# A change to a kernel

A Trainium2 kernel in raw Bass. Each change is traced through the code before it is run; then its result is given, and at the end why.

## The inputs

From the reference program:

~~~python
D_MODEL = 1024
BATCH = 1
SEQ = 256
DEPTH = 2
N_EVEN = (DEPTH + 1) // 2
N_ODD = DEPTH // 2
EPS = 1e-6
ATTN_WIDTH = D_MODEL // 2
CONV_WIDTH = D_MODEL // 2
DA_HEADS = 4
DA_HEAD_DIM = ATTN_WIDTH // (2 * DA_HEADS)
DA_V_DIM = 2 * DA_HEAD_DIM
Q_BLOCK = 128
CONV_KERNEL = 31
CONV_GROUPS = 8
AB_IN_WIDTH = 3 * ATTN_WIDTH + 2 * CONV_WIDTH
HGRN_HEADS = 8
HGRN_KDIM = D_MODEL // HGRN_HEADS
HGRN_VDIM = D_MODEL // HGRN_HEADS
HGRN_CHUNK = 32
HGRN_IN_WIDTH = 4 * D_MODEL
FFN_DENSE = 2816
N_EXPERTS = 8
TOP_K = 2
FFN_EXPERT = 3584
kernel_name = 'hybrid_diffattn_conformer_hgrn2_moe'
_drawn_inputs = setup_inputs
def setup_inputs(seed: int = 0) -> dict:
    key = jax.random.key(seed)
    ks = jax.random.split(key, 22)
    def normal(k, shape, scale):
        return jax.random.normal(k, shape, jnp.float32) * scale
    def gain(k, shape):
        return 1.0 + normal(k, shape, 0.02)
    return {
        'x': normal(ks[0], (BATCH, SEQ, D_MODEL), 1.0),
        'mix_norm': gain(ks[1], (DEPTH, D_MODEL)),
        'ffn_norm': gain(ks[2], (DEPTH, D_MODEL)),
        'ab_w_in': normal(ks[3], (N_EVEN, D_MODEL, AB_IN_WIDTH), D_MODEL ** -0.5),
        'ab_w_out': normal(ks[4], (N_EVEN, ATTN_WIDTH + CONV_WIDTH, D_MODEL), (ATTN_WIDTH + CONV_WIDTH) ** -0.5),
        'da_q_gain': gain(ks[5], (N_EVEN, DA_HEAD_DIM)),
        'da_k_gain': gain(ks[6], (N_EVEN, DA_HEAD_DIM)),
        'da_lambda': normal(ks[7], (N_EVEN, 4, DA_HEAD_DIM), 0.1),
        'da_subln': gain(ks[8], (N_EVEN, DA_V_DIM)),
        'conv_dw': normal(ks[9], (N_EVEN, CONV_KERNEL, CONV_WIDTH), CONV_KERNEL ** -0.5),
        'conv_dw_bias': normal(ks[10], (N_EVEN, CONV_WIDTH), 0.01),
        'conv_gn_gain': gain(ks[11], (N_EVEN, CONV_WIDTH)),
        'conv_gn_bias': normal(ks[12], (N_EVEN, CONV_WIDTH), 0.01),
        'hgrn_w_in': normal(ks[13], (N_ODD, D_MODEL, HGRN_IN_WIDTH), D_MODEL ** -0.5),
        'hgrn_lb_logits': normal(ks[14], (N_ODD, HGRN_HEADS * HGRN_KDIM), 0.5),
        'hgrn_norm': gain(ks[15], (N_ODD, D_MODEL)),
        'hgrn_w_out': normal(ks[16], (N_ODD, D_MODEL, D_MODEL), D_MODEL ** -0.5),
        'ffn_w_in': normal(ks[17], (N_EVEN, D_MODEL, 2 * FFN_DENSE), D_MODEL ** -0.5),
        'ffn_w_out': normal(ks[18], (N_EVEN, FFN_DENSE, D_MODEL), FFN_DENSE ** -0.5),
        'moe_router': normal(ks[19], (N_ODD, D_MODEL, N_EXPERTS), D_MODEL ** -0.5),
        'moe_w_in': normal(ks[20], (N_ODD, N_EXPERTS, D_MODEL, 2 * FFN_EXPERT), D_MODEL ** -0.5),
        'moe_w_out': normal(ks[21], (N_ODD, N_EXPERTS, FFN_EXPERT, D_MODEL), FFN_EXPERT ** -0.5),
    }
def setup_inputs(seed=0):
    import zlib
    import numpy as np
    out = dict(_drawn_inputs(seed))
    spreads = {}
    factors = {'da_k_gain': 9.224,
     'conv_dw_bias': 3.763,
     'conv_gn_gain': 13.393,
     'conv_gn_bias': 26.574,
     'hgrn_norm': 28.762,
     'da_subln': 6.353,
     'ffn_norm': 6.685}
    for name, (base, spread) in spreads.items():
        noise = np.random.default_rng([zlib.crc32(name.encode()), seed]).standard_normal(out[name].shape)
        drawn = base * np.exp(spread * noise) if base else spread * noise
        out[name] = __import__('jax').numpy.asarray(drawn.astype(out[name].dtype))
    for name, factor in factors.items():
        out[name] = (out[name] * factor).astype(out[name].dtype)
    return out
~~~

## The kernel

This version passes the check below. Parts that the changes do not touch are left out, as marked.

~~~python
import math
from contextlib import ExitStack
import concourse.bass as bass
from concourse import mybir
ALU = mybir.AluOpType
ACT = mybir.ActivationFunctionType
AX = mybir.AxisListType
F32 = mybir.dt.float32
F32R = mybir.dt.float32r
BF16 = mybir.dt.bfloat16
I8 = mybir.dt.int8
I32 = mybir.dt.int32
P = 128
T = 256
TT = T // P
D = 1024
KC = D // P
UC = 256
UNIT = KC * UC
OC = UNIT // D
R = 6
S = 3
# ... lines 23 to 27 left out
HH = 8
# ... lines 29 to 32 left out
U_AB_IN, N_AB_IN = 0, 10
U_AB_OUT, N_OUT = 10, 4
U_FFN = 14
FFN_STEPS = 11
U_HG_IN, N_HG_IN = U_FFN + 3 * FFN_STEPS, 16
U_HG_OUT = U_HG_IN + N_HG_IN
U_MOE = U_HG_OUT + N_OUT
# ... lines 40 to 45 left out
AB_ORDER = [1536, 2048, 1792, 2304, 0, 256, 512, 768, 1024, 1280]
HG_ORDER = [1024 + 256 * i for i in range(4)] + [256 * i for i in range(4)] \
    + [3072 + 256 * i for i in range(3)] + [2048 + 256 * i for i in range(4)] + [3072 + 256 * 3]
C_MIX, C_FFN, C_HN, C_LB, C_DWB, C_GG, C_GB, C_SUB, C_QG, C_KG = 0, 16, 32, 40, 48, 52, 56, 60, 61, 62
# ... lines 50 to 54 left out
GROUPS = PAIRS * (HH // 2) * TT
def build(nc, A, out):
    with ExitStack() as ctx:
        def sb(name, shape, dt=F32):
            return ctx.enter_context(nc.sbuf_tensor(name, shape, dt))
        def sem(name):
            return ctx.enter_context(nc.semaphore(name))
        bank = ctx.enter_context(nc.psum_tensor("bank", [P, 8, 512], F32))
# ... lines 63 to 68 left out
        h_h = sb("h_h", [P, KC, T], F32R)
        h_l = sb("h_l", [P, KC, T], F32R)
# ... lines 71 to 75 left out
        earlier = sb("earlier", [P, TT, NE, NE], I8)
# ... lines 77 to 80 left out
        eps = sb("eps", [P, 1])
# ... lines 82 to 86 left out
        warm = sb("warm", [P, 16])
        ident_h = sb("ident_h", [P, P], BF16)
        sb("spare", [P, 16])
        def phase(items):
            made = []
            with ExitStack() as inner:
                for n, shape, dt in items:
                    made.append(inner.enter_context(nc.sbuf_tensor(n, shape, dt)))
            return made
        (diag_b, ident_b, mask_b, conv_y, sig, q_raw, sq, rs, q_t, k_t, v_n,
         p_0, p_1, w_t, conv_in, lam, smx, nmx, ssum, rsum, par_rows, dw_rows, lam_rows, lam_prod) = phase([
            ("diag_b", [P, 2 * PE_TAPS - 16, P], F32), ("ident_b", [P, P], BF16), ("mask_b", [P, P], BF16),
            ("conv_y", [P, 4, T], F32),
            ("sig", [P, 512], F32), ("q_raw", [P, 4, 512], F32), ("sq", [P, 2, 512], F32), ("rs", [P, 2, 512], F32),
            ("q_t", [P, 2, HEADS, T], F32), ("k_t", [P, HEADS, T], F32), ("v_n", [P, TT, 512], F32),
            ("p_0", [P, 2, HEADS, P], F32), ("p_1", [P, 2, HEADS, T], F32), ("w_t", [P, HEADS, 384], F32),
            ("conv_in", [P, 4, TAPS - 1 + T], F32), ("lam", [P, 8], F32),
# ... lines 104 to 108 left out
        key_t, qry_t, val_n, lf_h, lf_l, att, dq, dk, decay, span, lmask, lb = phase([
            ("key_t", [P, HH, T], F32), ("qry_t", [P, HH, T], F32), ("val_n", [P, TT, D], F32),
            ("lf_h", [P, TT, D], F32R), ("lf_l", [P, TT, D], F32R), ("att", [P, HH, 3, P], F32),
            ("dq", [P, 2, 512], F32), ("dk", [P, 2, 512], F32), ("decay", [P, 2, 512], F32), ("span", [P, 5, 2, P], F32R),
            ("lmask", [P, 7, P], I8), ("lb", [P, 5, HH], F32)])
        (gain_row, x_g, x_b, sel, scat, hs_h, hs_l, m_silu, m_act, ma_h, ma_l, y_h, y_l,
         logit_t, logit, pick, above, chosen, rank, comb) = phase([
            ("gain_row", [P, D], F32), ("x_g", [P, TT, D], F32), ("x_b", [P, 3, TT, D], BF16),
            ("sel", [P, 2, TT, P], BF16), ("scat", [P, T], F32R),
            ("hs_h", [P, 2, KC, P], F32R), ("hs_l", [P, 2, KC, P], F32R), ("m_silu", [P, MC], F32), ("m_act", [P, MC], F32),
            ("ma_h", [P, 2, MC], F32R), ("ma_l", [P, 2, MC], F32R), ("y_h", [P, D], F32R), ("y_l", [P, D], F32R),
# ... lines 120 to 125 stand in the diff
        def qk_inv_of(i):
            return rs[:, i, :] if i < 2 else p_0[:, i - 2, :, :].rearrange("p h t -> p (h t)")
        gate_t = xn[:].rearrange("p a (b t) -> p (a b) t", t=T)
        def o_sqs(j):
            return key_t[:, 2 * j:2 * j + 2, :].rearrange("p a t -> p (a t)")
        def o_inv(j):
            return qry_t[:, 2 * j:2 * j + 2, :].rearrange("p a t -> p (a t)")
        def o_nrm(j):
            return (dq, dk)[j // 2][:, j % 2, :]
        log_f = att[:, :, 0:2, :].rearrange("p h a t -> p h (a t)")
        w_in = [sem(f"w_in{i}") for i in range(R)]
# ... lines 137 to 141 left out
        const, dve_const = sem("const"), sem("dve_const")
        n_sq, n_eps, n_rms, n_rs, n_xn, n_t, n_high, n_low = (
            sem(f"n_{k}") for k in "sq eps rms rs xn t high low".split())
# ... lines 145 to 152 left out
        hg_ev, hg_d, hg_ln, hg_t, hg_h, hg_l, hg_gg, hg_z = (sem(f"hg_{k}") for k in "ev d ln t h l gg z".split())
        hd, hd_cp, sp_d, sp_e, sp_m, sp_k, sp_s, sp_c0, sp_c1 = (sem(k) for k in "hd hd_cp sp_d sp_e sp_m sp_k sp_s sp_c0 sp_c1".split())
        o_o, o_sq, o_ms, o_ln, o_rs, o_n, o_g, o_h, o_l = (sem(f"o_{k}") for k in "o sq ms ln rs n g h l".split())
# ... lines 156 to 160 left out
        n_const = {}
# ... lines 162 to 165 left out
        ab_in, ab_out = in_cols(A["ab_w_in"][0]), out_rows(A["ab_w_out"][0])
        ffn_in, ffn_out = in_cols(A["ffn_w_in"][0]), out_rows(A["ffn_w_out"][0])
        hg_in, hg_out = in_cols(A["hgrn_w_in"][0]), out_rows(A["hgrn_w_out"][0])
        FFN_UP = FFN_STEPS * UC
        MOE_UP = MOE_STEPS * MC
        def as_in(t, slot):
# ... lines 172 to 202 left out
        def load(sp, u0, view, src, rounds=0):
            if u0 >= R:
                wait_split(sp, u0 - R, rounds)
            sp.dma_start(view(raw, u0 % R), src).then_inc(w_in[u0 % R], 16)
        def split_high(act, u0, rounds=0):
            act.wait_ge(w_in[u0 % R], 16 * (u0 // R + 1) + 16 * rounds)
            if u0 >= S:
                act.wait_ge(w_used, u0 - S + 1 + R * rounds)
            act.activation(w_h[:, u0 % S, :], raw[:, u0 % R, :], ACT.Copy).then_inc(w_high, 1)
        def split_low(eng, u0, rounds=0):
            eng.wait_ge(w_high, u0 + 1 + R * rounds)
            eng.tensor_tensor(w_l[:, u0 % S, :], raw[:, u0 % R, :], w_h[:, u0 % S, :],
                              ALU.subtract).then_inc(w_low, 1)
        block = ctx.enter_context(nc.Block())
        def param_rows(eng, done, *rows):
            for src, at in rows:
# ... lines 219 to 221 left out
        def _(pool):
            made = [0]
            def step(ins):
                made[0] += 1
                ins.then_inc(const, 1)
                pool.wait_ge(const, made[0])
            def select(view, pattern, base, cm, op=ALU.is_ge, fill=0.0):
                step(pool.affine_select(out=view, in_=view, compare_op=op, fill=fill, base=base, pattern=pattern,
                                        channel_multiplier=cm))
            step(pool.memset(ident[:], 0.0))
            select(ident[:], [[-1, P]], 0, 1, ALU.not_equal, 1.0)
# ... lines 233 to 238 stand in the diff
                pool.dma_start(router[:], A["moe_router"][0].rearrange("(c p) e -> p c e", p=P)).then_inc(rout_in, 16)
            step(pool.memset(ones_b[:], 1.0))
            step(pool.memset(mean_all[:], 1.0 / P))
            step(pool.memset(mean_64[:], 1.0 / HD))
            select(mean_64[:, 0:HD], [[0, HD]], HD - 1, -1)
            select(mean_64[:, HD:P], [[0, HD]], -HD, 1)
            step(pool.memset(ident_b[:], 0.0))
# ... lines 246 to 253 stand in the diff
            step(pool.memset(before_b[:], 1.0))
            select(before_b[:], [[1, P]], -1, -1)
            step(pool.memset(earlier[:], 1))
            select(earlier[:], [[0, TT], [1, NE], [-1, NE]], -1, 0)
            for r in range(2):
                step(pool.iota(slot_no[:, r, :], pattern=[[1, P]], base=CAP * r + 1, channel_multiplier=0,
                               allow_small_or_imprecise_dtypes=True))
                if CAP < P:
                    step(pool.memset(slot_no[:, r, CAP:P], -5.0))
            step(pool.iota(expert_no[:], pattern=[[-1, NE]], base=NE, channel_multiplier=0,
                           allow_small_or_imprecise_dtypes=True))
            n_const["early"] = made[0]
# ... lines 266 to 273 left out
            for n, h in enumerate(LEVELS):
                nb = P // (2 * h)
                for view in ([span[:, n // 2, n % 2, :]] if n < 6 else [span[:, 3, 0, :], span[:, 4, 0, :]]):
                    v = view.rearrange("p (b s r) -> p b s r", s=2, r=h)
                    select(v[:, :, 1, :], [[-2 * h, nb], [0, h]], -h, 1)
                    select(v[:, :, 1, :], [[2 * h, nb], [1, h]], h, -1)
                    select(v[:, :, 0, :], [[-2 * h, nb], [-1, h]], -1, 1)
                    select(v[:, :, 0, :], [[2 * h, nb], [0, h]], h - 1, -1)
                v = lmask[:, n, :].rearrange("p (b s r) -> p b s r", s=2, r=h)
                step(pool.memset(v[:, :, 1, :], 1))
                select(v[:, :, 1, :], [[-2 * h, nb], [0, h]], 0, 1)
                select(v[:, :, 1, :], [[2 * h, nb], [0, h]], h - 1, -1)
            select(span[:, 3, 1, :], [[-1, P]], -1, 1)
            select(span[:, 4, 1, :], [[1, P]], 0, -1)
            n_const["all"] = made[0]
            def gate_gain(heads):
                for h in heads:
                    pool.tensor_scalar(gate_t[:, h, :], gate_t[:, h, :], par[:, C_HN + h:C_HN + h + 1], None,
                                       ALU.mult).then_inc(hg_gg, 1)
            pool.wait_ge(hg_ev, 15)
            gate_gain(range(HH - 2))
# ... lines 295 to 304 left out
                        h = LEVELS[2 * p + li]
                        ins = pool.tensor_tensor(half_of(level_of(dk, g, li), h, 0), half_of(k, h, 0),
                                                 half_of(level_of(decay, g, li), h, 0), ALU.mult)
                    elif tt == 0:
                        ins = pool.tensor_tensor(level_of(dk, g, li), k, level_of(decay, g, li), ALU.mult)
                ins.then_inc(sp_k, 1)
            pool.wait_ge(hg_ev, 20)
            gate_gain((HH - 2, HH - 1))
            pool.wait_ge(o_ms, 4)
            pool.dma_start(gain_row[:], A["ffn_norm"][1:2, :].to_broadcast([P, D])).then_inc(gain_in, 16)
        @block.sync
# ... lines 316 to 326 stand in the diff
            def ffn_ab(u0, step, rounds=0):
                load(sp, u0, as_in, ffn_in[:, :, bass.ds(step * UC, UC)], rounds)
                load(sp, u0 + 1, as_in, ffn_in[:, :, bass.ds(step * UC + FFN_UP, UC)], rounds)
            ffn_ab(U_FFN, 0)
            ffn_ab(U_FFN + 2, 1)
            load(sp, U_FFN + 4, as_out, ffn_out[0])
            with sp.Fori(0, 4) as j:
                for k in (0, 1):
                    u0 = U_FFN + 5 + 3 * k
                    ffn_ab(u0, j * 2 + (2 + k), j)
                    load(sp, u0 + 2, as_out, ffn_out[j * 2 + (1 + k)], j)
            ffn_ab(U_FFN + 29, 10)
            load(sp, U_FFN + 31, as_out, ffn_out[9])
            load(sp, U_FFN + 32, as_out, ffn_out[10])
            for i in range(N_HG_IN):
                load(sp, U_HG_IN + i, as_in, hg_in[:, :, HG_ORDER[i]:HG_ORDER[i] + UC])
            for i in range(N_OUT):
                load(sp, U_HG_OUT + i, as_out, hg_out[i])
            w1, w2 = A["moe_w_in"][0], A["moe_w_out"][0]
            def moe_pair(u0, e, step, rounds):
                for up in range(2):
                    for half in range(2):
                        src = in_cols(w1[e])[:, half * KH:(half + 1) * KH, up * MOE_UP + step * MC:up * MOE_UP + (step + 1) * MC]
                        load(sp, u0 + 2 * up + half, as_half, src, rounds)
            def moe_rows(u0, e, step, rounds):
                for half in range(2):
                    load(sp, u0 + half, as_out, out_rows(w2[e])[2 * step + half], rounds)
# ... lines 354 to 358 left out
            def moe_round(r):
                moe_pair(U_MOE + r * MOE_UNITS, 0, 0, 0)
                moe_experts(r, moe_body, sp.Fori)
            moe_round(0)
            sp.wait_ge(r_flag, 1)
            over = sp.value_load(flag[0:1, 0:1], min_val=0, max_val=1)
            with sp.If(over > 0):
                moe_round(1)
            for half in range(2):
                for tt in range(TT):
                    v = slice(half * 512, (half + 1) * 512)
                    sp.wait_ge(m_add, over * (4 * NE) + (4 * NE - 3 + 2 * half + tt))
                    sp.dma_start(out[0, tt * P:(tt + 1) * P, v], x[:, tt, v]).then_inc(stored, 16)
            sp.wait_ge(stored, 16 * 4)
        @block.vector
        def _(dve):
            dve.memset(eps[:], EPS).then_inc(dve_const, 1)
# ... lines 376 to 385 left out
            def norm_scale(n, tt):
                dve.wait_ge(n_rms, TT * n + tt + 1)
                dve.reciprocal(n_stat[:, n, 4, tt:tt + 1], n_stat[:, n, 3, tt:tt + 1]).then_inc(n_rs, 1)
# ... lines 389 to 396 left out
            def token_rest(tt):
                dve.wait_ge(x_high, tt + 1)
                dve.tensor_tensor(x_g[:, tt, :], x_g[:, tt, :], x_b[:, 0, tt, :], ALU.subtract).then_inc(x_gain, 1)
            def token_low(tt):
                dve.wait_ge(x_mid, tt + 1)
                dve.tensor_tensor(x_b[:, 2, tt, :], x_g[:, tt, :], x_b[:, 1, tt, :], ALU.subtract).then_inc(x_low, 1)
# ... lines 403 to 415 left out
            def norm_low(n, col):
                for j in range(4):
                    dve.wait_ge(n_high, 8 * n + 2 * j + 2)
                    b = j if n == 3 else 4 + j
                    for c in range(2):
                        dve.scalar_tensor_tensor(out=h_l[:, 2 * j + c, :], in0=bank[:, b, c * T:(c + 1) * T],
                                                 scalar=par[:, col + 2 * j + c:col + 2 * j + c + 1], in1=h_h[:, 2 * j + c, :],
                                                 op0=ALU.mult, op1=ALU.subtract).then_inc(n_low, 1)
# ... lines 424 to 446 left out
            def conv_taps(i, first, end):
                if first == 0:
                    dve.wait_ge(c_g, i + 1)
                    for c in (2 * i, 2 * i + 1):
                        dve.tensor_scalar(conv_y[:, c, :], conv_in[:, c, 0:T], dw[:, c:c + 1], par[:, C_DWB + c:C_DWB + c + 1],
                                          ALU.mult, ALU.add).then_inc(c_y, 1)
                    first = 1
                with dve.Fori(first, end) as k:
                    for c in (0, 1):
                        ch = 2 * i + c
                        dve.wait_ge(c_y, k * 2 + (2 * TAPS * i + c - 1))
                        dve.scalar_tensor_tensor(out=conv_y[:, ch, :], in0=conv_in[:, ch, bass.ds(k, T)],
# ... lines 459 to 470 left out
            dve.wait_ge(const, n_const["early"])
            split_low(dve, 3)
            conv_value(0)
            for u in range(4, N_AB_IN + 1):
# ... lines 475 to 483 left out
            dve.tensor_tensor(lam[:, 4:5], lam[:, 3:4], lam[:, 2:3], ALU.subtract).then_inc(lam_d, 1)
            dve.wait_ge(lam_d, 4)
            dve.tensor_scalar(lam[:, 5:6], lam[:, 4:5], -LAM_INIT, None, ALU.add).then_inc(lam_d, 1)
            def row_max(b):
                n, w, idx = (4, P, 4 * b) if b < 2 else (2, T, 8 + 2 * (b - 2))
# ... lines 489 to 493 left out
            def weights(qt, pr):
                dve.wait_ge(s_ex, 8 * qt + 8)
                dve.reciprocal(rsum[:, 8 * qt:8 * qt + 8], ssum[:, 8 * qt:8 * qt + 8]).then_inc(s_rc, 1)
# ... lines 497 to 521 left out
            for b in range(2):
                dve.wait_ge(a_h, b + 1)
                dve.tensor_tensor(h_l[:, 2 * b:2 * b + 2, :], q_raw[:, b, :].rearrange("p (a t) -> p a t", a=2),
                                  h_h[:, 2 * b:2 * b + 2, :], ALU.subtract).then_inc(a_l, 1)
# ... lines 526 to 530 left out
            for b in range(2):
                dve.wait_ge(g_m, b + 1)
                v = conv_y[:, 2 * b:2 * b + 2, :]
                dve.tensor_tensor(v, v, bank[:, 2 + b, :].rearrange("p (a t) -> p a t", a=2), ALU.subtract).then_inc(g_c, 1)
# ... lines 535 to 539 left out
            for b in range(2):
                dve.wait_ge(g_h, b + 1)
                dve.tensor_tensor(h_l[:, 4 + 2 * b:6 + 2 * b, :], conv_y[:, 2 * b:2 * b + 2, :], h_h[:, 4 + 2 * b:6 + 2 * b, :],
                                  ALU.subtract).then_inc(g_l, 1)
            dve.wait_ge(r_high, 1)
            dve.tensor_tensor(router_l[:], router[:], router_h[:], ALU.subtract).then_inc(r_low, 1)
# ... lines 546 to 557 left out
            def ffn_low(s0, j2, par_s):
                dve.wait_ge(f_high, j2 + (s0 + 1))
                dve.tensor_tensor(act_l[:, par_s, :], act_f[:], act_h[:, par_s, :], ALU.subtract).then_inc(f_low, 1)
# ... lines 561 to 577 left out
            dve.tensor_tensor(lb[:, 0, :], par[:, C_LB:C_LB + HH], par[:, C_LB:C_LB + HH], ALU.subtract).then_inc(lb_d, 1)
            dve.wait_ge(lb_d, 2)
            dve.reciprocal(lb[:, 2, :], lb[:, 1, :]).then_inc(lb_d, 1)
# ... lines 581 to 583 left out
            dve.tensor_tensor(lb[:, 0, :], lb[:, 3, :], lb[:, 3, :], ALU.subtract).then_inc(lb_d, 1)
# ... lines 585 to 589 left out
            for i in range(N_HG_IN - 1):
                if i < 4:
                    dve.wait_ge(hg_ev, 2 * i + 2)
# ... lines 593 to 600 left out
                if i == 13:
                    for q in range(4):
# ... lines 603 to 605 left out
                        dve.tensor_tensor(lf_l[:, tt, v], bank[:, 2 + q, :], lf_h[:, tt, v], ALU.subtract).then_inc(hg_l, 1)
# ... lines 607 to 642 left out
            dve.wait_ge(const, n_const["all"])
# ... lines 644 to 648 left out
            own(3)
            dve.wait_ge(hd_cp, 4)
            for g in range(GROUPS):
                if 0 < g < GROUPS - 1:
                    decayed(g + 1)
                keep(g, 0)
                if g:
                    keep(g - 1, 1)
            keep(GROUPS - 1, 1)
            split_low(dve, U_HG_OUT + 1)
# ... lines 659 to 669 stand in the diff
                    hg_low(j - 1)
                if j == 3:
                    split_low(dve, U_HG_OUT + 2)
                    dve.wait_ge(hg_gg, HH)
                dve.wait_ge(o_n, j + 1)
                v = o_nrm(j).rearrange("p (a t) -> p a t", a=2)
                dve.tensor_tensor(v, v, gate_t[:, 2 * j:2 * j + 2, :], ALU.mult).then_inc(o_g, 1)
            hg_low(3)
            for u in range(U_HG_OUT, U_MOE - 2):
                split_low(dve, u + 3)
# ... lines 680 to 684 left out
            def step(ins):
                done[0] += 1
                ins.then_inc(r_d, 1)
                dve.wait_ge(r_d, done[0])
# ... lines 689 to 691 left out
            dve.tensor_copy(logit_t[:], bank[0:NE, 4, 0:T]).then_inc(r_lc, 1)
# ... lines 693 to 704 left out
            n_const["sel"] = done[0]
# ... lines 706 to 709 left out
            def gates():
# ... lines 711 to 716 left out
                step(dve.tensor_tensor(pick[:, 4, :], pick[:, 1, :], pick[:, 0, :], ALU.subtract))
                n_const["exp"] = done[0]
            def combine():
                dve.wait_ge(r_e, 1)
                step(dve.tensor_scalar(pick[:, 6, :], pick[:, 5, :], 1.0, None, ALU.add))
                step(dve.reciprocal(pick[:, 7, :], pick[:, 6, :]))
# ... lines 723 to 738 left out
            def gather_low(n, b):
                for i in range(2):
                    dve.wait_ge(m_hh, n * 2 + (i + 1))
                    dve.tensor_tensor(hs_l[:, b, 4 * i:4 * i + 4, :], bank[:, 5 + i, :].rearrange("p (c t) -> p c t", c=4),
                                      hs_h[:, b, 4 * i:4 * i + 4, :], ALU.subtract).then_inc(m_hl, 1)
# ... lines 744 to 746 left out
            def moe_low(s, b):
                dve.wait_ge(m_ah, s + 1)
                dve.tensor_tensor(ma_l[:, b, :], bank[:, 2, :], ma_h[:, b, :], ALU.subtract).then_inc(m_al, 1)
            def out_low(n, i):
                dve.wait_ge(m_yh, n * 2 + (i + 1))
                dve.tensor_tensor(y_l[:, i * 512:(i + 1) * 512], bank[:, 3 + i, :],
                                  y_h[:, i * 512:(i + 1) * 512], ALU.subtract).then_inc(m_yl, 1)
# ... lines 754 to 826 left out
        def _(act):
            act.wait_ge(const, n_const["rows"])
# ... lines 829 to 834 left out
            def table(func):
                act.activation(warm[:, tables[0]:tables[0] + 1], eps[:], func)
                tables[0] += 1
            def norm_sums(n):
                act.wait_ge(dve_const, 1)
                table(ACT.Sqrt)
                def rms(tt):
                    act.wait_ge(n_sq, 4 * n + 2 * tt + 2)
                    act.wait_ge(n_eps, TT * n + tt + 1)
                    act.activation(n_stat[:, n, 3, tt:tt + 1], n_stat[:, n, 1, tt:tt + 1], ACT.Sqrt, scale=1.0 / D,
                                   bias=n_stat[:, n, 2, tt:tt + 1]).then_inc(n_rms, 1)
# ... lines 846 to 855 left out
            def norm_high(n, col):
                if n == 0:
                    act.wait_ge(par_cp, 1)
                for j in range(4):
                    act.wait_ge(n_t, 4 * n + j + 1)
                    b = j if n == 3 else 4 + j
                    for c in range(2):
                        act.activation(h_h[:, 2 * j + c, :], bank[:, b, c * T:(c + 1) * T], ACT.Copy,
                                       scale=par[:, col + 2 * j + c:col + 2 * j + c + 1]).then_inc(n_high, 1)
            def inv_rms(n, count, src, dst, ready, ln, rs_sem, before=None):
                for i in range(n, n + count):
# ... lines 867 to 869 left out
                    act.activation(dst(i), src(i), ACT.Ln, bias=eps[:]).then_inc(ln, 1)
                for i in range(n, n + count):
                    act.wait_ge(ln, i + 1)
                    act.activation(dst(i), dst(i), ACT.Exp, scale=-0.5).then_inc(rs_sem, 1)
            norm_sums(0)
            split_high(act, 0)
            norm_high(0, C_MIX)
            table(ACT.Sigmoid)
            split_high(act, 1)
            split_high(act, 2)
            def values(u):
                act.activation(v_n[:, :, (u - 8) * UC:(u - 7) * UC], bank[:, AB_BANK[u], :].rearrange("p (a f) -> p a f", a=TT),
                               ACT.Copy).then_inc(v_cp, 1)
            for u in range(N_AB_IN):
# ... lines 884 to 888 left out
                if 4 <= u < 8:
# ... lines 890 to 892 left out
                    act.activation(q_raw[:, i, :], bank[:, AB_BANK[u], :], ACT.Copy).then_inc(qk_raw, 1)
# ... lines 894 to 896 left out
                split_high(act, u + 3)
                if u == 3:
                    table(ACT.Ln)
# ... lines 900 to 902 left out
            act.activation(lam[:, 2:4], lam[:, 0:2], ACT.Exp).then_inc(lam_e, 1)
            def numerators(b):
                act.wait_ge(s_nm, b + 1)
                n = 4 if b < 2 else 2
                for g in range(n):
                    idx = 4 * b + g if b < 2 else 8 + 2 * (b - 2) + g
                    c, h = (b, g) if b < 2 else ((b - 2) // 2, 2 * ((b - 2) % 2) + g)
                    w = P if b < 2 else T
                    dst = p_0[:, c, h, :] if b < 2 else p_1[:, c, h, :]
                    act.activation(dst, bank[:, 2 + b, g * w:(g + 1) * w], ACT.Exp, scale=HD ** -0.5,
                                   bias=nmx[:, idx:idx + 1], accum_out=ssum[:, idx:idx + 1]).then_inc(s_ex, 1)
            def scaled(qt, pr):
                act.wait_ge(s_rc, 2 * qt + 1)
                for h in range(HEADS):
                    act.activation(pr[:, 0, h, :], pr[:, 0, h, :], ACT.Copy,
                                   scale=rsum[:, 8 * qt + h:8 * qt + h + 1]).then_inc(s_p0, 1)
# ... lines 919 to 924 left out
            table(ACT.Ln)
            for h in range(HEADS):
                act.wait_ge(a_t, h + 1)
                act.activation(w_t[:, h, :], bank[:, 2 + h, 0:384], ACT.Copy).then_inc(a_wt, 1)
# ... lines 929 to 933 left out
            for b in range(2):
                act.wait_ge(a_of, b + 1)
                act.activation(h_h[:, 2 * b:2 * b + 2, :], q_raw[:, b, :].rearrange("p (a t) -> p a t", a=2), ACT.Copy).then_inc(a_h, 1)
            table(ACT.Ln)
# ... lines 938 to 942 left out
            table(ACT.Silu)
            for b in range(2):
                act.wait_ge(g_n, b + 1)
                for c in (2 * b, 2 * b + 1):
                    act.activation(conv_y[:, c, :], conv_y[:, c, :], ACT.Silu, scale=par[:, C_GG + c:C_GG + c + 1],
                                   bias=par[:, C_GB + c:C_GB + c + 1]).then_inc(g_s, 1)
                act.wait_ge(g_s, 2 * b + 2)
                act.activation(h_h[:, 4 + 2 * b:6 + 2 * b, :], conv_y[:, 2 * b:2 * b + 2, :], ACT.Copy).then_inc(g_h, 1)
            act.wait_ge(rout_in, 16)
            act.activation(router_h[:], router[:], ACT.Copy).then_inc(r_high, 1)
            for u in range(U_AB_OUT, U_FFN - 1):
                split_high(act, u + 3)
            norm_sums(1)
            norm_high(1, C_FFN)
            table(ACT.Silu)
            split_high(act, U_FFN + 2)
            def ffn_gate(s0, j2, s_par, a_used):
# ... lines 960 to 962 left out
                act.activation(silu_g[:], bank[:, s_par, :], ACT.Silu).then_inc(f_silu, 1)
            def ffn_high(s0, j2, s_par):
# ... lines 965 to 967 left out
                act.activation(act_h[:, s_par, :], act_f[:], ACT.Copy).then_inc(f_high, 1)
            ffn_gate(0, 0, 0, U_FFN + 1)
            split_high(act, U_FFN + 3)
            ffn_high(0, 0, 0)
            split_high(act, U_FFN + 4)
            split_high(act, U_FFN + 5)
            ffn_gate(1, 0, 1, U_FFN + 3)
            split_high(act, U_FFN + 6)
            ffn_high(1, 0, 1)
            split_high(act, U_FFN + 7)
            split_high(act, U_FFN + 8)
            with act.Fori(0, 4) as j:
                for k in (0, 1):
                    ffn_gate(2 + k, j * 2, k, U_FFN + 6 + 3 * k + j * 6)
                    split_high(act, U_FFN + 9 + 3 * k, j)
                    ffn_high(2 + k, j * 2, k)
                    split_high(act, U_FFN + 10 + 3 * k, j)
                    split_high(act, U_FFN + 11 + 3 * k, j)
            ffn_gate(10, 0, 0, U_FFN + 30)
            split_high(act, U_FFN + 33)
            ffn_high(10, 0, 0)
            split_high(act, U_FFN + 34)
            norm_sums(2)
            norm_high(2, C_MIX + 8)
            table(ACT.Sigmoid)
            split_high(act, U_HG_IN + 2)
            act.wait_ge(lb_d, 1)
            act.activation(lb[:, 1, :], lb[:, 0, :], ACT.Exp).then_inc(lb_d, 1)
            for i in range(N_HG_IN - 1):
                if i == N_HG_IN - 2:
                    table(ACT.Exp)
# ... lines 999 to 1001 left out
                if i < 4:
                    act.activation(log_f[:, c:c + 2, :], src, ACT.Sigmoid).then_inc(hg_ev, 1)
                    act.activation(key_t[:, c:c + 2, :], src, ACT.Sigmoid, scale=-1.0).then_inc(hg_ev, 1)
                elif i < 8:
                    act.activation(qry_t[:, c:c + 2, :], src, ACT.Silu).then_inc(hg_ev, 1)
                elif i < 11:
                    if i == 8:
                        act.wait_ge(n_t, 12)
                    act.activation(gate_t[:, c:c + 2, :], src, ACT.Silu).then_inc(hg_ev, 1)
                else:
                    act.activation(val_n[:, :, (i - 11) * UC:(i - 10) * UC], src, ACT.Copy).then_inc(hg_ev, 1)
                if i < N_HG_IN - 2:
                    split_high(act, U_HG_IN + i + 3)
                if i == 11:
                    for q in range(4):
                        act.wait_ge(hg_d, 3 * 4)
                        act.activation(log_f[:, 2 * q:2 * q + 2, :], log_f[:, 2 * q:2 * q + 2, :], ACT.Ln).then_inc(hg_ln, 1)
                if i == 13:
                    for q in range(4):
                        act.wait_ge(hg_t, q + 1)
                        tt, hq = q // 2, q % 2
                        act.activation(lf_h[:, tt, hq * 512:(hq + 1) * 512], bank[:, 2 + q, :], ACT.Copy).then_inc(hg_h, 1)
            for g in range(GROUPS):
                act.wait_ge(sp_d, g + 1)
                if g >= 2:
# ... lines 1027 to 1055 stand in the diff
            norm_high(3, C_FFN + 8)
            for tt in range(TT):
                act.wait_ge(x_gain, tt + 1)
                act.activation(x_b[:, 0, tt, :], x_g[:, tt, :], ACT.Copy).then_inc(x_high, 1)
            for tt in range(TT):
                act.wait_ge(x_gain, TT + tt + 1)
                act.activation(x_b[:, 1, tt, :], x_g[:, tt, :], ACT.Copy).then_inc(x_mid, 1)
            split_high(act, U_MOE + 2)
            table(ACT.Exp)
            def gather_high(n, b):
                for i in range(2):
                    act.wait_ge(m_gat, n * 2 + (i + 1))
                    act.activation(hs_h[:, b, 4 * i:4 * i + 4, :], bank[:, 5 + i, :].rearrange("p (c t) -> p c t", c=4), ACT.Copy).then_inc(m_hh, 1)
            def moe_gate(s, u0, rounds):
# ... lines 1070 to 1072 left out
                act.activation(m_silu[:], bank[:, 0, :], ACT.Silu).then_inc(m_si, 1)
            def moe_high(s, b):
                act.wait_ge(m_t, s + 1)
                act.activation(ma_h[:, b, :], bank[:, 2, :], ACT.Copy).then_inc(m_ah, 1)
            def out_high(n, i, used):
# ... lines 1078 to 1081 left out
                act.activation(y_h[:, i * 512:(i + 1) * 512], bank[:, 3 + i, :], ACT.Copy).then_inc(m_yh, 1)
            def moe_body(e, n, j, s, u0, rounds, hb, b, first, last):
# ... lines 1084 to 1089 left out
                if j == 4:
# ... lines 1091 to 1095 left out
                    act.activation(scat[:], bank[:, 7, 0:T], ACT.Copy).then_inc(m_scat, 1)
                split_high(act, u0 + 3, rounds)
                moe_high(s, b)
                split_high(act, u0 + 4, rounds)
                moe_gate(s + 1, u0 + 1, rounds)
                split_high(act, u0 + 5, rounds)
                split_high(act, u0 + 6, rounds)
                if final:
                    moe_high(s + 1, 1 - b)
                split_high(act, u0 + 7, rounds)
                if not final:
                    split_high(act, u0 + 8, rounds)
            def moe_round(r):
                u = U_MOE + r * MOE_UNITS
                n0, s0 = r * NE, r * NE * MOE_STEPS
                if r:
                    act.activation(m_silu[:, 0:1], eps[:], ACT.Silu)
                    for i in range(3):
                        split_high(act, u + i)
                gather_high(n0, 0)
                split_high(act, u + 3)
                if r == 0:
                    act.wait_ge(r_d, n_const["exp"])
                    act.activation(pick[:, 5, :], pick[:, 4, :], ACT.Exp).then_inc(r_e, 1)
                    table(ACT.Silu)
                split_high(act, u + 4)
                moe_gate(s0, u + 1, 0)
                split_high(act, u + 5)
                split_high(act, u + 6)
# ... lines 1125 to 1133 left out
        def _(pe):
# ... lines 1135 to 1138 left out
            def keep_warm(n, b):
                for _ in range(n):
                    pe.matmul(bank[:, b, :].rearrange("p (a t) -> p a t", a=4), ident_h[:],
                              ident_h[:].unsqueeze(1).to_broadcast([P, 4, P]), start=True, stop=True)
            def unit_to_features(u0, b, rounds=0, norm=None, midway=None):
                wait_split(pe, u0, rounds)
                wh, wl = as_in(w_h, u0 % S), as_in(w_l, u0 % S)
                for mch in range(2):
# ... lines 1147 to 1149 left out
                    for c in range(KC):
                        if norm is not None and mch == 0:
                            pe.wait_ge(n_low, KC * norm + c + 1)
                        last = three(bank[:, b, mch * T:(mch + 1) * T], wh[:, c, f], wl[:, c, f], h_h[:, c, :], h_l[:, c, :],
                                     c == 0, c == KC - 1)
                last.then_inc(w_used, 1)
            def unit_to_tokens(u0, b, midway=None):
                wait_split(pe, u0)
                wh, wl = as_in(w_h, u0 % S), as_in(w_l, u0 % S)
                for tt in range(TT):
# ... lines 1160 to 1162 left out
                    for c in range(KC):
                        last = three(bank[:, b, tt * UC:(tt + 1) * UC], h_h[:, c, t], h_l[:, c, t], wh[:, c, :], wl[:, c, :],
                                     c == 0, c == KC - 1)
                last.then_inc(w_used, 1)
            def unit_out(u0, ah, al, first, last_unit, rounds=0, midway=None):
                wait_split(pe, u0, rounds)
                wh, wl = as_out(w_h, u0 % S), as_out(w_l, u0 % S)
                def part(c, tt, half):
                    v = slice(half * 512, (half + 1) * 512)
                    return three(bank[:, 4 + 2 * tt + half, :], ah(c, tt), al(c, tt), wh[:, c, v], wl[:, c, v],
                                 first and c == 0, last_unit and c == OC - 1)
                if last_unit:
                    for tt in range(TT):
                        for half in range(2):
                            for c in range(OC):
                                last = part(c, tt, half)
                            if tt + half < 2:
                                last.then_inc(o_part, 1)
                else:
                    for c in range(OC):
                        if c == 1 and midway is not None:
                            midway()
                        for tt in range(TT):
                            for half in range(2):
                                last = part(c, tt, half)
                last.then_inc(w_used, 1)
            def norm_turn(n):
                if n:
                    keep_warm(3, 3)
                    pe.wait_ge(x_add, 4 * n)
                for tt in range(TT):
                    for j in range(4):
                        if j % 2 == 0:
                            pe.wait_ge(n_xn, 2 * (TT * n + tt) + j // 2 + 1)
                        b = j if n == 3 else 4 + j
                        for c in range(2):
                            last = pe.transpose(bank[:, b, c * T + tt * P:c * T + (tt + 1) * P],
                                                xn[:, tt, (2 * j + c) * P:(2 * j + c + 1) * P], ident[:])
                        if tt == TT - 1:
# ... lines 1202 to 1208 stand in the diff
            pe.transpose(bank[:, 0, 0:P], par_rows[:], ident[:]).then_inc(par_t, 1)
            pe.transpose(bank[:, 1, 0:P], dw_rows[:], ident[:]).then_inc(par_t, 1)
            pe.wait_ge(par_cp, 2)
            free = {4: (c_g, 1), 5: (c_s, 1), 6: (c_g, 2), 7: (c_s, 2), 8: (qk_sq, 1), 9: (qk_sq, 2)}
            def qk_mean(i):
                pe.wait_ge(qk_sq, i + 1)
                pe.matmul(bank[:, 4 + i, :], mean_64[:], sq[:, i % 2, :], start=True, stop=True).then_inc(qk_ms, 1)
            for u in range(N_AB_IN):
                if u in free:
                    pe.wait_ge(*free[u])
# ... lines 1219 to 1226 left out
            pe.wait_ge(const, n_const["early"])
            for b in range(6):
                qt = 0 if b < 2 else 1
                c = b if b < 2 else (b - 2) // 2
                n, w = (4, P) if qt == 0 else (2, T)
# ... lines 1232 to 1239 left out
            def conv_part(c, k0, k1):
                pe.wait_ge(c_diag, (c + 1) * PE_TAPS)
                for k in range(k0, k1):
                    first = TAPS - PE_TAPS + k
                    last = pe.matmul(bank[:, 0, c * T:(c + 1) * T], diag(c * PE_TAPS + k), conv_in[:, 2 + c, first:first + T],
# ... lines 1245 to 1254 left out
            for b in range(2):
                for h in (2 * b, 2 * b + 1):
                    pe.wait_ge(a_wt, h + 1)
                    o = (h % 2) * T
                    pe.matmul(bank[:, 6 + b, o:o + T], v_n[:, 0, h * P:(h + 1) * P], w_t[:, h, 0:T], start=True, stop=False,
                              skip_group_check=True)
                    last = pe.matmul(bank[:, 6 + b, o + P:o + T], v_n[:, 1, h * P:(h + 1) * P], w_t[:, h, T:T + P], start=False,
                                     stop=True, skip_group_check=True)
                last.then_inc(a_o, 1)
            def from_h(i):
                return (lambda c, tt: h_h[:, 2 * i + c, tt * P:(tt + 1) * P]), (lambda c, tt: h_l[:, 2 * i + c, tt * P:(tt + 1) * P])
            def ab_out_unit(i, midway=None):
                pe.wait_ge(*((a_l, i + 1) if i < 2 else (g_l, i - 1)))
                unit_out(U_AB_OUT + i, *from_h(i), i == 0, i == N_OUT - 1, midway=midway)
# ... lines 1269 to 1284 left out
            def ffn_out_unit(s0, j, b, first, last_unit, u0=None):
                pe.wait_ge(f_low, j * 2 + (s0 + 1))
                unit_out(U_FFN + 3 * s0 + 4 if u0 is None else u0, lambda c, tt: act_h[:, b, c * T + tt * P:c * T + (tt + 1) * P],
                         lambda c, tt: act_l[:, b, c * T + tt * P:c * T + (tt + 1) * P], first, last_unit, j)
# ... lines 1289 to 1306 left out
            for i in range(N_HG_IN - 1):
                if i >= 2:
                    pe.wait_ge(hg_ev, 2 * (i - 1) if i < 6 else i + 3)
# ... lines 1310 to 1320 left out
            def spans(g):
# ... lines 1322 to 1326 left out
                for a in range(2):
                    f = slice((2 * hp + a) * P, (2 * hp + a + 1) * P)
                    pe.matmul(bank[:, b, a * T:(a + 1) * T], lf_h[:, tt, f], mm, start=True, stop=False)
                    last = pe.matmul(bank[:, b, a * T:(a + 1) * T], lf_l[:, tt, f], mm, start=False, stop=True)
# ... lines 1331 to 1349 left out
            def head_outputs(j):
# ... lines 1351 to 1354 left out
                for h in (2 * j, 2 * j + 1):
                    o = (h % 2) * T
                    pe.matmul(bank[:, O_BANK[j], o:o + T], val_n[:, 0, h * P:(h + 1) * P], att[:, h, 0:2, :], start=True, stop=False,
                              skip_group_check=True)
                    last = pe.matmul(bank[:, O_BANK[j], o + P:o + T], val_n[:, 1, h * P:(h + 1) * P], att[:, h, 2, :], start=False,
                                     stop=True, skip_group_check=True)
                last.then_inc(o_o, 1)
            def head_means(j):
# ... lines 1363 to 1365 left out
                pe.matmul(bank[:, 2 + j, :], mean_all[:], o_sqs(j), start=True, stop=True).then_inc(o_ms, 1)
            pe.wait_ge(const, n_const["all"])
            pe.wait_ge(hg_ev, 18)
            pe.wait_ge(hg_l, 4)
            spans(0)
            pe.wait_ge(hg_ev, 19)
# ... lines 1372 to 1380 left out
                    spans(g + 2)
                scores(g)
                if g >= GROUPS - 5 and g % 2 == 1 and g < GROUPS - 1:
                    head_outputs((g - (GROUPS - 5)) // 2)
            head_outputs(2)
            for j in range(3):
                head_means(j)
            head_outputs(3)
            pe.wait_ge(o_ln, 1)
            unit_to_features(U_HG_OUT - 1, 2, midway=lambda: head_means(3))
            for i in range(N_OUT):
# ... lines 1392 to 1398 stand in the diff
                pe.wait_ge(n_low, KC * 3 + c + 1)
                three(bank[0:NE, 4, 0:T], router_h[:, c, :], router_l[:, c, :], h_h[:, c, :], h_l[:, c, :], c == 0, False)
                last = pe.matmul(bank[0:NE, 4, 0:T], router_l[:, c, :], h_l[:, c, :], start=False, stop=c == KC - 1,
                                 skip_group_check=True)
            last.then_inc(r_lt, 1)
            pe.wait_ge(r_lc, 1)
            for tt in range(TT):
                last = pe.transpose(bank[:, 5, tt * NE:(tt + 1) * NE], logit_t[:, tt * P:(tt + 1) * P], ident[0:NE, 0:NE])
            last.then_inc(r_lg, 1)
            keep_warm(8, 7)
            pe.wait_ge(r_d, n_const["sel"])
# ... lines 1410 to 1412 left out
            keep_warm(3, 7)
# ... lines 1414 to 1423 left out
            def gather_first():
                def rows(i, parts, first, final):
# ... lines 1426 to 1434 left out
                for i in range(2):
                    rows(i, (0, 1), True, False)
                pe.wait_ge(x_low, TT)
                for i in range(2):
                    rows(i, (2,), False, True).then_inc(m_gat, 1)
            def turn_selection(b):
                for tt in range(TT):
                    last = pe.matmul(bank[:, 7, tt * P:(tt + 1) * P], sel[:, b, tt, :], ident_h[:], start=True, stop=True)
# ... lines 1443 to 1538 left out
def kernel(**inputs):
# ... lines 1540 to 1548 left out
    out = nc.dram_tensor("out", (1, T, D), F32, kind="ExternalOutput").ap()
    build(nc, args, out)
    return run_bass_kernel_spmd(nc, [arrays], core_ids=[0]).results[0]["out"]
~~~

## The check

Each version is built for the chip and then run in the instruction-level simulator with its race detector on. The run must end, and the outputs must be finite and agree with the reference within bounds. A version can fail by a data race, a semaphore race, a deadlock, NaN or inf, wrong values, a read of memory that it has not written, or a refusal by the build. The simulator fills memory that was never written with NaN and refuses most reads of bytes that still belong to an earlier tile. The race detector takes semaphore waits and drains, with what follows from them, as order. Queue order serves between TensorE's matmuls and transposes, except in the row-tile case below; on another engine it does not order a compute instruction's write after an earlier compute instruction's read, whatever the distance. It also counts as data races, when nothing orders them, two engines on one PSUM bank and 32-partition quadrant, reads included; two matmuls from different row tiles of one tiling mode into one bank and quadrant; and two Pool instructions in which different Q7 cores both read or both write the same 16 partitions, the cores being counted from each operand's start partition. A wait on an engine's compute instruction covers its earlier compute instructions. Most reads of SBUF or PSUM bytes last written under another tensor's name are refused, padding included.

## Change 1, to the kernel above

~~~diff
--- before.py
+++ after.py
@@ -120,6 +120,7 @@
             ("logit_t", [NE, T], F32), ("logit", [P, 12, 2, NE], F32), ("pick", [P, 12, 2], F32),
             ("above", [P, 2, TT, NE, NE], F32), ("chosen", [P, 3, 64], BF16),
             ("rank", [P, TT * (NE + 1)], F32), ("comb", [P, TT * (NE + 1)], F32)])
+        out_h, out_l = (v[:].rearrange("p a d -> p (a d)").rearrange("p (c t) -> p c t", t=T) for v in (lf_h, lf_l))
         diag_a = xn[:].rearrange("p a (b t) -> p (a b) t", t=P)
         def diag(n):
             return diag_a[:, n, :] if n < 16 else diag_b[:, n - 16, :]
@@ -233,6 +234,9 @@
             step(pool.memset(par_rows[:], 0.0))
             step(pool.memset(dw_rows[:], 0.0))
             n_const["rows"] = made[0]
+            step(pool.memset(ident_h[:], 0.0))
+            select(ident_h[:], [[-1, P]], 0, 1, ALU.not_equal, 1.0)
+            n_const["warm"] = made[0]
             with nc.allow_non_contiguous_dma(reason="small parameters, loaded once"):
                 param_rows(pool, par_in_pool, (A["conv_dw_bias"], C_DWB), (A["conv_gn_gain"], C_GG), (A["conv_gn_bias"], C_GB))
                 pool.dma_start(lam_rows[:], A["da_lambda"].rearrange("o a b -> o (a b)").to_broadcast([P, 4 * HD])).then_inc(lam_in, 16)
@@ -246,8 +250,6 @@
             select(ident_b[:], [[-1, P]], 0, 1, ALU.not_equal, 1.0)
             step(pool.memset(mask_b[:], 0.0))
             select(mask_b[:], [[-1, P]], 0, 1, ALU.is_ge, NEG)
-            step(pool.memset(ident_h[:], 0.0))
-            select(ident_h[:], [[-1, P]], 0, 1, ALU.not_equal, 1.0)
             step(pool.memset(conv_in[:, :, 0:TAPS - 1], 0.0))
             step(pool.memset(q_t[HD:P, 0, :, :], 0.0))
             step(pool.memset(q_t[0:HD, 1, :, :], 0.0))
@@ -316,11 +318,12 @@
         def _(sp):
             for tt in range(TT):
                 sp.dma_start(x[:, tt, :], A["x"][0, tt * P:(tt + 1) * P, :]).then_inc(x_in, 16)
+            load(sp, U_AB_IN, as_in, ab_in[:, :, AB_ORDER[0]:AB_ORDER[0] + UC])
             sp.wait_ge(const, n_const["rows"])
             with nc.allow_non_contiguous_dma(reason="small parameters, loaded once"):
                 sp.dma_start(dw_rows[0:TAPS * 4, :], A["conv_dw"].rearrange("o k (c p) -> (o k c) p", p=P)).then_inc(par_in, 16)
                 param_rows(sp, par_in, (A["ffn_norm"], C_FFN), (A["hgrn_norm"], C_HN), (A["hgrn_lb_logits"], C_LB))
-            for i in range(N_AB_IN):
+            for i in range(1, N_AB_IN):
                 load(sp, U_AB_IN + i, as_in, ab_in[:, :, AB_ORDER[i]:AB_ORDER[i] + UC])
             for i in range(N_OUT):
                 load(sp, U_AB_OUT + i, as_out, ab_out[i])
@@ -659,11 +662,9 @@
             dve.wait_ge(hg_gg, HH - 2)
             def hg_low(j):
                 dve.wait_ge(o_h, j + 1)
-                dve.tensor_tensor(h_l[:, 2 * j:2 * j + 2, :], o_nrm(j).rearrange("p (a t) -> p a t", a=2),
-                                  h_h[:, 2 * j:2 * j + 2, :], ALU.subtract).then_inc(o_l, 1)
+                dve.tensor_tensor(out_l[:, 2 * j:2 * j + 2, :], o_nrm(j).rearrange("p (a t) -> p a t", a=2),
+                                  out_h[:, 2 * j:2 * j + 2, :], ALU.subtract).then_inc(o_l, 1)
             for j in range(4):
-                dve.wait_ge(o_ln, j + 1)
-                dve.reciprocal(o_inv(j), o_inv(j)).then_inc(o_rs, 1)
                 dve.wait_ge(o_rs, j + 1)
                 dve.tensor_tensor(o_nrm(j), bank[:, O_BANK[j], :], o_inv(j), ALU.mult).then_inc(o_n, 1)
                 if j >= 1:
@@ -1027,29 +1028,38 @@
                     act.wait_ge(sp_m, g - 1)
                     act.wait_ge(sp_k, g - 1)
                 act.activation(decay[:, g % 2, :], bank[:, (0, 1, 6)[g % 3], :], ACT.Exp).then_inc(sp_e, 1)
-            table(ACT.Sqrt)
+            table(ACT.Ln)
             def head_square(j):
                 act.wait_ge(o_o, j + 1)
                 act.activation(o_sqs(j), bank[:, O_BANK[j], :], ACT.Square).then_inc(o_sq, 1)
+            def head_log(j):
+                act.wait_ge(o_ms, j + 1)
+                act.activation(o_inv(j), bank[:, 2 + j, :], ACT.Ln, bias=eps[:]).then_inc(o_ln, 1)
             def head_root(j):
-                act.wait_ge(o_ms, j + 1)
-                act.activation(o_inv(j), bank[:, 2 + j, :], ACT.Sqrt, bias=eps[:]).then_inc(o_ln, 1)
+                act.wait_ge(o_ln, j + 1)
+                act.activation(o_inv(j), o_inv(j), ACT.Exp, scale=-0.5).then_inc(o_rs, 1)
+            def head_high(j):
+                act.wait_ge(o_g, j + 1)
+                act.activation(out_h[:, 2 * j:2 * j + 2, :], o_nrm(j).rearrange("p (a t) -> p a t", a=2), ACT.Copy).then_inc(o_h, 1)
             head_square(0)
             head_square(1)
             split_high(act, U_HG_OUT + 1)
             head_square(2)
             for j in range(3):
+                head_log(j)
+            for j in range(3):
                 head_root(j)
             head_square(3)
+            head_high(0)
+            head_log(3)
+            head_high(1)
             head_root(3)
             table(ACT.Silu)
+            head_high(2)
             act.wait_ge(w_used, U_HG_OUT)
-            for j in range(4):
-                if j == 3:
-                    act.activation(gate_t[:, HH - 2:HH, :], bank[:, 2, :].rearrange("p (a t) -> p a t", a=2), ACT.Silu).then_inc(hg_ev, 1)
-                    split_high(act, U_HG_OUT + 2)
-                act.wait_ge(o_g, j + 1)
-                act.activation(h_h[:, 2 * j:2 * j + 2, :], o_nrm(j).rearrange("p (a t) -> p a t", a=2), ACT.Copy).then_inc(o_h, 1)
+            act.activation(gate_t[:, HH - 2:HH, :], bank[:, 2, :].rearrange("p (a t) -> p a t", a=2), ACT.Silu).then_inc(hg_ev, 1)
+            split_high(act, U_HG_OUT + 2)
+            head_high(3)
             for u in range(U_HG_OUT, U_MOE - 1):
                 split_high(act, u + 3)
             norm_sums(3)
@@ -1202,7 +1212,8 @@
                             last.then_inc(n_t, 1)
                     if tt == 0:
                         keep_warm(WARM[n], 4 if n == 3 else 3)
-            pe.wait_ge(const, n_const["rows"])
+            pe.wait_ge(const, n_const["warm"])
+            keep_warm(16, 3)
             norm_turn(0)
             pe.wait_ge(par_in, 16 * 10)
             pe.wait_ge(par_in_pool, 16 * 3)
@@ -1392,7 +1403,9 @@
                 pe.wait_ge(o_l, i + 1)
                 if i == 0:
                     pe.wait_ge(o_n, 2)
-                unit_out(U_HG_OUT + i, *from_h(i), i == 0, i == N_OUT - 1)
+                    pe.wait_ge(o_ln, 4)
+                unit_out(U_HG_OUT + i, lambda c, tt: out_h[:, 2 * i + c, tt * P:(tt + 1) * P],
+                         lambda c, tt: out_l[:, 2 * i + c, tt * P:(tt + 1) * P], i == 0, i == N_OUT - 1)
             norm_turn(3)
             pe.wait_ge(r_low, 1)
             for c in range(KC):
~~~

### Trace

1. Hunks in order.
   - Views `out_h`, `out_l` of `lf_h`, `lf_l` ([P, 2, 1024] F32R seen as [P, 8, 256]).
   - Pool: the `ident_h` build moves up, and `n_const["warm"]` is added. Its old place is removed.
   - SP: the load of unit 0 moves before the `const` wait, and the loop starts at 1.
   - DVE: `hg_low` uses `out_l`/`out_h`, and the reciprocal with its `o_ln` wait goes.
   - ACT: Sqrt becomes Ln then Exp (`o_ln`, `o_rs`). `head_high` is interleaved, writes `out_h`, and increments `o_h`.
   - PE start: wait on `warm`, then `keep_warm(16, 3)` on bank 3.
   - PE output units: new wait `o_ln` 4, operands `out_h`/`out_l`.

2. Views. "p a d -> p (a d)" is contiguous, 2048 elements, and splits into 8 x 256. `out_h[:, 2j:2j+2, :]` for j = 0..3 covers all 8 rows. Dtype F32R equals that of `h_h`/`h_l`, and dim 0 stays the partitions, so the operands are legal for ACT, DVE and PE. All writes and reads go under the names `lf_h`/`lf_l`. No space is added.

3. Start-up on Pool and PE. `step` increments `const` and waits, so `const >= n_const["warm"]` means `ident_h` is complete, and `ident` is earlier still. Pool has no dependency before that point. `keep_warm` writes all of bank 3 with `start=True`; its stationary operand and broadcast moving operand are the finished `ident_h`. Could another engine be on bank 3? Nothing has been produced from PSUM yet, and norm 0 transposes go to banks 4 to 7. The total of `const` steps up to "early" is unchanged (two moved, none added). Only Pool increments `const`.

4. Early load. `load(sp, 0, ...)` has u0 < R, so no split wait. It writes slot 0 of `raw` and adds 16 to `w_in[0]`, as before; `split_high(act, 0)` waits for 16. The loop from 1 keeps each unit loaded once. The declaration of `raw` is left out. Whether its bytes are shared with a phase tile cannot be seen, but unit 0 was loaded in the same start-up stretch before.

5. Overlay of `lf_h`: is it still read when `head_high(0)` writes it? The printed reader is `spans(g)`. ACT has waited `sp_d` up to GROUPS, and then `o_o` 4 in `head_square(3)`, which stands before `head_high(0)`. `head_outputs(3)` is issued after every `spans` and `scores`, and matmuls complete in program order (the Trainium skill's TensorE page). So all PE reads of `lf_h` and `lf_l` are done. DVE's reads of `lf_h` in the `hg_l` subtraction are behind `pe.wait_ge(hg_l, 4)`, hence behind `o_o`. DVE writes `out_l` after `o_h`, inheriting the same order.

6. Later overlays of those bytes. Phase 2 offsets: `key_t` 0, `qry_t` 8192, `val_n` 16384, `lf_h` 24576, `lf_l` 32768 to 40960. Phase 3: `gain_row` 0, `x_g` 4096, `x_b` 12288, `sel` 24576, `scat` 25600, `hs_h` 26624, `hs_l` 34816 to 43008. Could one of those be written while `unit_out` reads `out_h`? The early one is `gain_row` (Pool after `o_ms` 4), over `key_t` heads 0 to 3; the means have then read `o_sqs`. `sel` follows router logits, `scat` and `hs_*` follow the gather. All of these come after `norm_turn(3)` and its `x_add` wait, which comes after the output matmuls. Closed.

7. ACT/DVE/PE progress, by hand.
   - PE: outputs 2, means 0 to 2, outputs 3, wait `o_ln` 1, unit U_HG_OUT-1 into bank 2 with mean 3 midway.
   - ACT: squares 0, 1, `split_high(U_HG_OUT+1)`, square 2, logs 0 to 2 (`o_ms` 1..3, giving `o_ln` 1..3), roots 0 to 2 (`o_rs` 1..3), square 3 (`o_o` 4).
   - DVE j=0: `o_rs` 1, `o_n` 1, `o_g` 1. ACT `head_high(0)` gives `o_h` 1.
   - ACT `head_log(3)` needs `o_ms` 4; PE's mean 3 needs square 3, already issued, and `o_ln` 1, already given.
   - DVE j=1: `o_n` 2, `hg_low(0)` on `o_h` 1, `o_g` 2; then `head_high(1)`.
   - `head_root(3)` on `o_ln` 4. DVE j=2: `hg_low(1)` on `o_h` 2, `o_g` 3; then `head_high(2)`.
   - ACT waits `w_used` U_HG_OUT (the PE unit alone), writes the last gate (`hg_ev` 20), and does `split_high(U_HG_OUT+2)`.
   - DVE j=3: `o_rs` 4, `hg_low(2)` on `o_h` 3, `split_low(U_HG_OUT+2)`, `hg_gg` HH from Pool after `hg_ev` 20, `o_g` 4; then `head_high(3)`, `hg_low(3)`.
   No cycle. The split order U_HG_OUT+1, +2, +3 is kept, so the `w_high` counts hold.

8. PSUM banks. Means go to bank 2+j; `unit_out` writes 4 to 7 after `o_l` 1. `o_l` 1 implies `o_h` 1, which covers ACT's earlier squares and `head_log(2)` on bank 4. `head_log(3)` on bank 5 now stands after `head_high(0)`: does `unit_out` race it? `pe.wait_ge(o_ln, 4)` is exactly that order. PE writes bank 2 only after `o_ln` 1, whose instruction is `head_log(0)`, the reader of bank 2. `norm_turn(3)` warms bank 3 after `head_log(1)`, covered by `o_h`.
   The values of `O_BANK` are left out. DVE's reads of the first two are held by `o_n` 2. For the last two, `hg_low(0)` still stands after the second `o_n` and before the third, so `o_l` 1 releases PE at the same point of DVE's stream as in the passing code. The relation between those reads and `unit_out` is not loosened.

9. In-place root. `head_root(j)` waits `o_ln` j+1 before reading `o_inv(j)`, then increments `o_rs`, which DVE waits on. Each of `o_ln` and `o_rs` is incremented by ACT alone in the printed lines. The removed DVE `o_ln` wait is implied by `o_rs`. `o_nrm` lies in `dq`/`dk`; its write follows `o_rs`, hence `o_ms`, which PE issues after all scores, so its old matmul readers are done.

10. Old `h_h` protection. `unit_to_features(U_HG_OUT-1)` reads `h_h`/`h_l` while `head_high(0..2)` run before the `w_used` wait. They write `out_h`, not `h_h`, so the early issue is harmless. The next `h_h` write is `norm_high(3)`, after `n_t` from PE; `norm_low` follows `n_high`.

11. Values. exp(-0.5 ln(ms + eps)) equals 1/sqrt(ms + eps). `eps` was waited for through `dve_const` in `norm_sums`. The argument is at least about 1e-6, so Ln is finite. `out_h` + `out_l` rebuilds the product as `h_h` + `h_l` did. The lambda's `i` is used inside the same trip. `table` is called as many times as before, so `warm` is not outgrown.

12. Weighing. No fault was found in the printed lines. The riskiest access is `unit_out` writing bank 5 while `head_log(3)` reads it, now later than `head_high(0)`; `pe.wait_ge(o_ln, 4)` closes it. Next is the overlay on `lf_h`, closed by `act.wait_ge(o_o, j + 1)` for j = 3. Remaining doubt lies in left-out lines (`O_BANK`, the waits in `head_outputs`). The forecast is a pass.

Verdict before the run: it passes the check (chance of passing: 87 in 100).

### Result

The version passed the check. It also gave the right result on a Trainium2 chip.

## Why change 1 passed

A near version failed with a data race:

~~~text
PsumBankConflict: PSUM bank conflict (core 0): PE WRITE(bank) and the earlier Activation READ(bank) both use PSUM bank 5, partitions 0-31, and nothing orders them: the earlier instruction is Activation instruction #289 and engine PE is only synchronized with Activation instructions through #288.
Prior Instruction I-6107 : ACT Activation wait:S[o_ms]>=4 out=[dt.float32@qry_t_set+1536:[[2048, 128], [1, 512]]] in=[dt.float32@bank_set+2560:[[4096, 128], [1, 512]], dt.float32@eps_set:[[1, 128], [1, 1]], 1, 0] func=ActivationFunctionType.Ln  update:S[o_ln]++1
[cut]
~~~

From that version to this one:

~~~diff
--- before.py
+++ after.py
@@ -1404,4 +1404,5 @@
                 if i == 0:
                     pe.wait_ge(o_n, 2)
+                    pe.wait_ge(o_ln, 4)
                 unit_out(U_HG_OUT + i, lambda c, tt: out_h[:, 2 * i + c, tt * P:(tt + 1) * P],
                          lambda c, tt: out_l[:, 2 * i + c, tt * P:(tt + 1) * P], i == 0, i == N_OUT - 1)
~~~

The place most likely to break is PSUM bank 5. `head_log(3)` reads `bank[:, 2 + j, :]`, bank 5, and now stands after `head_high(0)` on ACT. `unit_out` writes `bank[:, 4 + 2 * tt + half, :]`, banks 4 to 7, once PE has passed `pe.wait_ge(o_l, i + 1)` and `pe.wait_ge(o_n, 2)`. For i = 0, `o_l` 1 follows `o_h` 1, which is `head_high(0)`. That covers only ACT instructions up to it, and the next one, the bank 5 read, is left out.

The added `pe.wait_ge(o_ln, 4)` closes this: the fourth `o_ln` is incremented by `head_log(3)` itself.

The near version lacks just that line. Its message names the pair: a PE write of bank 5 against ACT instruction #289, `func=ActivationFunctionType.Ln` with `wait:S[o_ms]>=4` and `update:S[o_ln]++1`, PE being ordered only through #288.

Before the change, all four `head_root` reads preceded the first `o_h` increment, so `o_l` 1 covered them.

The rule, that two engines on one bank and quadrant must be ordered, stands in the message and in the Trainium skill's PSUM page, which reports a hardware error for such a collision. The near version was not run on a chip.

The trace in hindsight. The forecast was right. Step 8 decided it: it placed the bank 5 read after `head_high(0)` and closed it with `pe.wait_ge(o_ln, 4)`, the very line that the near version lacks.



Step 4 left open whether `raw` shares bytes with a phase tile, as its declaration is left out; step 8 rested partly on the unprinted values of `O_BANK`. Step 6 added up phase offsets from the printed shapes and took the phases to start at one address; the lists of phases 2 and 3 are printed in full. The pass settles these for the checker, and the right result on the chip agrees with it.

When a PSUM read moves later on its engine than the semaphore increment that used to cover it, list the banks that the waiting engine reads or writes next, and check that some wait names that read's own increment or that of a later compute instruction on its engine, or that a drain of that engine after the read, with what follows from it, orders the two.
